# Gated convolution and windowed attention layer with sinks and RMS norms

A Trainium2 kernel in raw Bass, and a series of changes to it. Each change is traced through the code, then its result is given.

The kernel handles 2048 tokens in two halves, and for each half it normalises and transposes `x` into `hT_hi` and `hT_lo`, then runs eight feature tiles of projections, convolution, attention and gating. The tensor engine does the projections as three matmuls per slice over a rounded part and a remainder (`w_hi`, `w_lo`, `hT_hi`, `hT_lo`), while the scalar engine rounds, the vector engine subtracts and gates, and the GpSimd engine normalises probabilities and sums squares. The sync engine streams weights through a ring of three slots and stores the gated tiles to `mixed_dram`. A second phase loads token tiles back into `mix_raw`, splits them and the slices of `w_out` (`wo_early`, `wo_late`) in the same way, multiplies, adds the residual and applies the final norm. Each engine runs its own program, and counting semaphores such as `job_done`, `wo_hi_ready` and `mix_hi_ready` order all of it.

## The inputs

The reference program's inputs, by name, type and shape:

~~~text
x: float32 [1, 2048, 1024]
norm_in: float32 [1, 1024]
w_in: float32 [1, 1024, 6400]
conv_w: float32 [1, 3, 1024]
attn_sinks: float32 [1, 16]
norm_conv_out: float32 [1, 1024]
norm_attn_out: float32 [1, 1024]
w_out: float32 [1, 2048, 1024]
norm_final: float32 [1024]
~~~

## The kernel

This version passes the check below. Parts that the changes do not touch are left out, as marked.

~~~python
from contextlib import ExitStack
import concourse.bass as bass
from concourse import mybir
F32 = mybir.dt.float32
F32R = mybir.dt.float32r
I32 = mybir.dt.int32
ALU = mybir.AluOpType
ACT = mybir.ActivationFunctionType
P = 128
SEQ, D_MODEL = 2048, 1024
KT = D_MODEL // P
HEADS, KV_HEADS, HD = 16, 2, 64
TILES = D_MODEL // P
PER_KV = TILES // KV_HEADS
BLOCK = 128
HALVES = 2
HALF = SEQ // HALVES
CHUNK = 512
CHUNKS = HALF // CHUNK
HBLK = HALF // BLOCK
UNIT_BLK = 2
UNITS = HBLK // UNIT_BLK
XT = HALF // P
TT = SEQ // P
MIX_KT = 2 * TILES
EPS = 1e-5
MASKED = -1e30
QSCALE = HD ** -0.5
Q, C, U, B, GC, GA = range(6)
TILE_JOBS = 6
HALF_TILES = 2 + TILE_JOBS * TILES
AHEAD = 2
LOAD_AHEAD = 3
RING = 3
HALF_JOBS = HALF_TILES * CHUNKS
KV_JOBS = 2 * CHUNKS
ITER_JOBS = TILE_JOBS * CHUNKS
JOB_ORDER = [(Q, 0), (Q, 1), (C, 0), (C, 1), (U, 0), (U, 1),
             (B, 0), (GC, 0), (GA, 0), (B, 1), (GC, 1), (GA, 1)]
KV_ORDER = [(0, 0), (1, 0), (0, 1), (1, 1)]
SQUARE_STEPS = 4 * CHUNKS
VECTOR_STEPS = 17
NEWTON = 5
WO_RAW = 3
WO_EARLY = 8
GROUP_KT = 4
# ... lines 47 to 65 left out
BANK_USE = bank_uses()
def build(nc, x, norm_in, w_in, conv_w, sinks, gain_conv, gain_attn, w_out, norm_final, out):
    ctx, ctx_a, ctx_b = ExitStack(), ExitStack(), ExitStack()
    NH = D_MODEL // CHUNK
    with ctx:
        def sem(name):
            return ctx.enter_context(nc.semaphore(name))
        def sems(name, n):
            return [sem(f"{name}{i}") for i in range(n)]
        def sb(name, shape, dt=F32):
            return ctx_a.enter_context(nc.sbuf_tensor(name, shape, dt))
        def sb_b(name, shape, dt=F32):
            return ctx_b.enter_context(nc.sbuf_tensor(name, shape, dt))
        def pb(name, shape):
            return ctx.enter_context(nc.psum_tensor(name, shape, F32))
        mixed_dram = nc.dram_tensor("mixed", [TT, P, MIX_KT, P], F32, kind="Internal").ap()
        ident = ctx.enter_context(nc.sbuf_tensor("ident", [P, P], F32))
        ones = ctx.enter_context(nc.sbuf_tensor("ones", [P, 1], F32))
        mix_ssq = ctx.enter_context(nc.sbuf_tensor("mix_ssq", [P, 2, TT], F32))
        mix_root = ctx.enter_context(nc.sbuf_tensor("mix_root", [P, 2, TT], F32))
        mix_r = ctx.enter_context(nc.sbuf_tensor("mix_r", [P, 2, TT], F32))
        z_stat = ctx.enter_context(nc.sbuf_tensor("z_stat", [P, 2, 4], F32))
# ... lines 88 to 121 left out
        ROWMAX, MAX, NEGMAX, SINKDIFF, ROWSUM, SINKEXP = range(6)
# ... lines 123 to 138 left out
        ctx.callback(ctx_b.close)
        def wo_part(kt, part):
            return wo_early[:, kt, part, :] if kt < WO_EARLY else wo_late[:, kt - WO_EARLY, part, :]
        flat_out = out_bank[:].rearrange("p a h q -> p (a h q)")
# ... lines 143 to 203 left out
        def job_no(hf, it, j, ch):
            return hf * HALF_JOBS + KV_JOBS + ITER_JOBS * it + JOB_ORDER.index((j, ch))
        def kv_job_no(hf, tile, ch):
            return hf * HALF_JOBS + KV_ORDER.index((tile, ch))
        def bank_use(hf, it, j, ch):
            k = JOB_ORDER.index((j, ch))
            return BANK_USE["last", hf, k] if isinstance(it, int) else BANK_USE["tiles", hf] + k
        def job_slot(hf, it, j, ch):
            return bank_use(hf, it, j, ch) % RING
        def evac_count(hf, it, j, ch):
            count = bank_use(hf, it, j, ch) // RING + 1
            return count if isinstance(it, int) else count + ITER_JOBS // RING * it
        def tile_slot(hf, j):
            return (hf * HALF_TILES + 2 + j) % RING
        def tile_no(hf, it, j):
            return hf * HALF_TILES + 2 + TILE_JOBS * it + j
        def landed_count(hf, it, j):
            return 16 * ((hf * HALF_TILES + 2 + j) // RING + 1) + 16 * (TILE_JOBS // RING) * it
        def unit_no(hf, it, u):
            return hf * UNITS * TILES + u + UNITS * it
        def squares_count(hf, it):
            return hf + 1 + SQUARE_STEPS * (hf * TILES + it)
        def gated_count(hf, it, k):
            return 2 * CHUNKS * (hf * TILES + it) + k + 1
        def tiles_of_half(eng, run):
            with eng.Fori(0, PER_KV) as i4:
                run(i4 + 0, 0, i4)
            with eng.Fori(0, PER_KV - 1) as i4:
                run(PER_KV + i4, 1, i4)
            run(TILES - 1, 1, 0)
# ... lines 234 to 241 left out
        def x_turn_bank(hf, t, c):
            return x_bank[2 * (t % 2) + c] if hf == 0 else job_bank[BANK_USE["x", t, c] % RING][:]
        block = ctx.enter_context(nc.Block())
        @block.sync
        def _(sp):
            def load_x(n, load):
                if 2 <= load < XT + 2:
                    sp.wait_ge(x_turned, 2 * (load - 1))
                elif XT + 2 <= load < 2 * XT + 2:
                    sp.wait_ge(x_squared, load - 1)
                elif load >= 2 * XT + 2:
                    sp.wait_ge(x_turned, 2 * (load - XT - 1))
                sp.dma_start(x_sb[:, load % 2, :], x[n * P:(n + 1) * P, :]).then_inc(x_landed[load % 2], 16)
            def load_w(n):
                if n >= RING:
                    sp.wait_ge(w_ready, n - RING + 1)
                sp.dma_start(w_raw[:, n % RING, :, :].rearrange("p k c -> p (k c)"), w_in[n % HALF_TILES]
                             ).then_inc(w_landed[n % RING], 16)
# ... lines 260 to 274 left out
            for hf in range(HALVES):
                for n in range(LOAD_AHEAD, 2 + LOAD_AHEAD):
                    load_w(hf * HALF_TILES + n)
                def tile(it, g, i4):
# ... lines 279 to 282 left out
                    for j in range(TILE_JOBS):
# ... lines 284 to 288 left out
                        sp.dma_start(w_raw[:, slot, :, :].rearrange("p k c -> p (k c)"),
                                     w_in[source % HALF_TILES if last else source]).then_inc(w_landed[slot], 16)
                        if last and hf == 0:
                            for t in range(2 + 2 * j, 4 + 2 * j) if j < 3 else ():
                                load_x(XT + t, XT + t)
                            if j == 3:
                                load_x(XT, 2 * XT)
                                load_x(XT + 1, 2 * XT + 1)
                    if last and hf == 1:
                        for kt in range(WO_RAW):
                            load_wo(kt)
                    for k in range(2 * CHUNKS):
                        for t in {2: (2,), 3: (3, 4, 5)}.get(k, ()) if last and hf == 0 else ():
                            load_x(XT + t, 2 * XT + t)
                        sp.wait_ge(gated_ready, gated_count(hf, it, k))
                        ch, branch = k // 2, k % 2
                        t0 = (hf * CHUNKS + ch) * (CHUNK // P)
                        sp.dma_start(mixed_dram[t0:t0 + CHUNK // P, :, TILES * branch + it, :].rearrange(
                            "t p c -> p t c"), gated[:, ch, :].rearrange("p (t c) -> p t c", c=P)
                            ).then_inc(stored[ch], 16)
                        if last and hf == 1 and k == 0:
                            for ch in range(CHUNKS):
                                sp.wait_ge(stored[ch], 16 * (2 * TILES + 1))
                            load_mix(0, 0)
                            sp.wait_ge(scores_done, unit_no(HALVES, 0, 0))
                            load_mix(1, 1)
                    if last and hf == 0:
                        for t in range(6, XT):
                            load_x(XT + t, 2 * XT + t)
                def load_wo(kt):
                    if kt == 0:
                        sp.wait_ge(x_turned, 2 * TT)
                    if kt >= WO_RAW:
                        sp.wait_ge(wo_ready, kt - WO_RAW + 1)
                    sp.dma_start(wo_raw[:, kt % WO_RAW, :], w_out[kt]).then_inc(wo_landed[kt % WO_RAW], 16)
                def load_mix(p, t):
                    sp.dma_start(mix_raw[:, p].rearrange("q k c -> q (k c)"),
                                 mixed_dram[t].rearrange("q k c -> q (k c)")).then_inc(mix_landed[p], 16)
                def load_residual(p, t):
                    sp.dma_start(z[:, p, :], x[bass.ts(t, P), :]).then_inc(res_landed[p], 16)
                tiles_of_half(sp, tile)
            for kt in range(WO_RAW, MIX_KT):
                load_wo(kt)
                if kt == WO_EARLY:
                    for ch in range(CHUNKS):
                        sp.wait_ge(stored[ch], 16 * (2 * HALVES * TILES + 1))
                    sp.wait_ge(mix_summed, HALVES)
                    load_residual(0, 0)
                    load_residual(1, 1)
# ... lines 338 to 345 left out
        def _(pool):
# ... lines 347 to 367 left out
            for hf in range(HALVES):
# ... lines 369 to 372 left out
                def tile(it, g, i4):
                    def normalise(u):
                        pool.wait_ge(rinv_ready, unit_no(hf, it, u) + 1)
                        nc.gpsimd.tensor_tensor(
                            probs[:, u % 2].rearrange("p h b k -> p (h b) k"),
                            probs[:, u % 2].rearrange("p h b k -> p (h b) k"),
                            smax[:, u % 2, ROWSUM, :].unsqueeze(2).to_broadcast([P, 4, 2 * BLOCK]),
                            ALU.mult).then_inc(probs_ready, 1)
# ... lines 381 to 392 left out
                    normalise(3)
                    pool.wait_ge(attn_ready, unit_no(hf, it, 1) + 2)
                    add_squares(attn_y, ssq_attn, 0, 1)
                    pool.wait_ge(evacuated[job_slot(hf, it, B, 1)], evac_count(hf, it, B, 1))
                    add_squares(conv_y, ssq_conv, 1, 2)
                    pool.wait_ge(attn_ready, unit_no(hf, it, 3) + 2)
                    add_squares(attn_y, ssq_attn, 1, 3)
                tiles_of_half(pool, tile)
# ... lines 401 to 407 left out
        def _(act):
            def split_w(slot, landed, used):
                act.wait_ge(w_landed[slot], landed)
                if used is not None:
                    act.wait_ge(job_done, used)
                nc.scalar.activation(w_hi[:, slot], w_raw[:, slot], ACT.Copy).then_inc(w_hi_ready, 1)
            def square_x(t, n, load, junk):
                act.wait_ge(x_landed[load % 2], 16 * (load // 2 + 1))
                if n >= 1 and load < XT:
                    act.wait_ge(x_squared, n)
                nc.scalar.activation(junk, x_sb[:, load % 2, :], ACT.Square,
                                     accum_out=x_stat[:, t, 0:1]).then_inc(x_squared, 1)
            def h_hi(hf, t):
                n = hf * XT + t
                for c in range(2):
                    act.wait_ge(x_turned, 2 * n + c + 1)
                    nc.scalar.activation(hT_hi[:, 4 * c:4 * c + 4, t * P:(t + 1) * P],
                                         x_turn_bank(hf, t, c).rearrange("p (k c) -> p k c", c=P),
                                         ACT.Copy).then_inc(h_hi_ready, 1)
            def k_hi(hf, ch):
                slot = BANK_USE["kv", hf, 0, ch] % RING
                cols = slice((1 + 4 * ch) * BLOCK, (5 + 4 * ch) * BLOCK)
                act.wait_ge(job_done, kv_job_no(hf, 0, ch) + 1)
                if hf > 0 and ch == 0:
                    act.wait_ge(k_ready, (CHUNKS + 1) * hf)
                for g in range(KV_HEADS):
                    rows = slice(HD * g, HD * g + HD)
                    other = slice(HD * (1 - g), HD * (1 - g) + HD)
                    nc.scalar.activation(keys[rows, g, 0, cols], job_bank[slot][rows, :], ACT.Copy)
                    ins = nc.scalar.activation(keys[other, g, 0, cols], job_bank[slot][rows, :], ACT.Copy)
                ins.then_inc(k_hi_ready, 1)
            def v_copy(hf, ch):
                slot = BANK_USE["kv", hf, 1, ch] % RING
                act.wait_ge(job_done, kv_job_no(hf, 1, ch) + 1)
                nc.scalar.activation(vT[:, ch, :], job_bank[slot][:], ACT.Copy).then_inc(evacuated[slot], 1)
            def split_w_static(n, used=None):
                split_w(n % RING, 16 * (n // RING + 1), used)
            def round_mix(p, t, wait):
                act.wait_ge(mix_landed[p], 8 * (t - p) + 16)
                if wait:
                    act.wait_ge(tile_done, t - 1)
                nc.scalar.activation(mix_hi[:, p], mix_raw[:, p], ACT.Copy).then_inc(mix_hi_ready, 1)
            junk = attn_y[:].rearrange("p a b -> p (a b)")
            for hf in range(HALVES):
                if hf == 0:
                    def prepare(t):
                        square_x(t, t, t, junk)
                        act.wait_ge(x_var, t + 1)
                        nc.scalar.activation(x_stat[:, t, 2:3], x_stat[:, t, 1:2], ACT.Sqrt).then_inc(x_rooted, 1)
                        if t in (1, 2):
                            split_w_static(t - 1)
                    prepare(0)
                    prepare(1)
                    for t in range(4):
                        if t + 2 < XT:
                            prepare(t + 2)
                        h_hi(0, t)
                    k_hi(0, 0)
                    split_w_static(2)
                    prepare(6)
                    h_hi(0, 4)
# ... lines 469 to 484 left out
                for ch in range(CHUNKS):
                    act.wait_ge(v_turned, hf * CHUNKS + ch + 1)
                    nc.scalar.activation(vals[:, 1 + 4 * ch:5 + 4 * ch, :, 0, :],
                                         turn_bank[ch][:].rearrange("p (b g d) -> p b g d", g=KV_HEADS, d=HD),
                                         ACT.Copy).then_inc(v_hi_ready, 1)
                def tile(it, g, i4):
                    last = isinstance(it, int)
# ... lines 492 to 499 left out
                    def q_hi(ch):
                        act.wait_ge(job_done, job_no(hf, it, Q, ch) + 1)
                        bank = job_bank[job_slot(hf, it, Q, ch)]
                        cols = slice(ch * CHUNK, (ch + 1) * CHUNK)
# ... lines 504 to 506 left out
                    def copy_c(ch):
                        act.wait_ge(job_done, job_no(hf, it, C, ch) + 1)
                        slot = job_slot(hf, it, C, ch)
                        nc.scalar.activation(c_sb[:, ch, :], job_bank[slot][:], ACT.Copy).then_inc(evacuated[slot], 1)
                    def exps(u):
                        act.wait_ge(max_ready, unit_no(hf, it, u) + 1)
                        for c in range(4):
                            nc.scalar.activation(probs[:, u % 2, c // 2, c % 2, :],
# ... lines 515 to 519 left out
                    def pT_round(u):
                        act.wait_ge(pv_done, unit_no(hf, it, u) + 1)
                        act.wait_ge(probs_turned, unit_no(hf, it, u) + 3)
                        for b in range(UNIT_BLK):
                            nc.scalar.activation(pT_hi[:, b, :], turn_bank[b][:], ACT.Copy).then_inc(pT_hi_ready, 1)
                    def shift(u):
                        act.wait_ge(attn_ready, unit_no(hf, it, u) + 1)
                        act.wait_ge(pv_done, unit_no(hf, it, u) + 2)
                        nc.scalar.activation(o_shift[0:HD], out_bank[HD:P, :, 0, :], ACT.Copy)
                        nc.scalar.activation(o_shift[HD:P], out_bank[0:HD, :, 1, :], ACT.Copy).then_inc(shifted, 1)
                    def tanh_gate(j, ch):
                        if j == GC:
                            act.wait_ge(evacuated[job_slot(hf, it, B, ch)], evac_count(hf, it, B, ch))
                        else:
                            act.wait_ge(gated_ready, gated_count(hf, it, 2 * ch))
                        act.wait_ge(job_done, job_no(hf, it, j, ch) + 1)
                        nc.scalar.activation(tanh_sb[:, ch, :], job_bank[job_slot(hf, it, j, ch)][:], ACT.Tanh,
                                             scale=0.5).then_inc(tanh_ready, 1)
                    ahead = last and hf == 0
                    def square_next(*tokens):
                        for t in tokens if ahead else ():
                            square_x(t, XT + t, XT + t, x_sb[:, t % 2, :])
# ... lines 542 to 556 left out
                    if ahead:
                        act.wait_ge(x_var, XT + 1)
                        nc.scalar.activation(x_stat[:, :, 2:3], x_stat[:, :, 1:2], ACT.Sqrt).then_inc(x_rooted, 1)
                    shift(0)
                    pT_round(1)
                    tanh_gate(GC, 0)
                    exps(3)
                    tanh_gate(GA, 0)
                    shift(1)
                    pT_round(2)
                    split_next(4)
                    if ahead:
                        h_hi(1, 0)
                    tanh_gate(GC, 1)
                    split_next(5)
                    if ahead:
                        h_hi(1, 1)
                    shift(2)
                    pT_round(3)
                    if last and hf == HALVES - 1:
                        act.wait_ge(job_done, job_no(hf, it, GC, 1) + 1)
                        round_mix(0, 0, False)
                    tanh_gate(GA, 1)
                    if ahead:
                        h_hi(1, 2)
                        h_hi(1, 3)
                    shift(3)
                tiles_of_half(act, tile)
            def round_wo(kt):
                act.wait_ge(wo_landed[kt % WO_RAW], 16 * (kt // WO_RAW + 1))
                nc.scalar.activation(wo_part(kt, 0), wo_raw[:, kt % WO_RAW, :], ACT.Copy).then_inc(wo_hi_ready, 1)
            def finish(p, t):
                first, final = isinstance(t, int) and t == 0, isinstance(t, int) and t == TT - 1
                if first:
                    round_mix(0, 2, True)
                elif not final and not (isinstance(t, int) and t == 1):
                    round_mix(1 - p, t + 1, True)
                if first:
                    act.wait_ge(mix_var, 1)
                    nc.scalar.activation(mix_root[:], mix_ssq[:], ACT.Sqrt).then_inc(mix_rooted, 1)
                act.wait_ge(z_ready, t + 1)
                nc.scalar.activation(wo_raw[:, 0, :], z[:, p, :], ACT.Square, accum_out=z_stat[:, p, 0:1]
                                     ).then_inc(z_squared, 1)
                act.wait_ge(z_var, t + 1)
                nc.scalar.activation(z_stat[:, p, 2:3], z_stat[:, p, 1:2], ACT.Sqrt).then_inc(z_rooted, 1)
            act.wait_ge(job_done, HALVES * HALF_JOBS)
            for kt in range(MIX_KT):
                if kt == GROUP_KT:
                    round_mix(1, 1, False)
                if kt == WO_EARLY:
                    act.wait_ge(mix_summed, HALVES)
                    for ch in range(CHUNKS):
                        act.wait_ge(stored[ch], 16 * (2 * HALVES * TILES + 1))
                round_wo(kt)
            tiles_of_tokens(act, finish)
        @block.vector
        def _(dve):
            steps = [0]
            def link(ins):
                steps[0] += 1
                ins.then_inc(dve_step, 1)
                dve.wait_ge(dve_step, steps[0])
            def split_w(n, slot):
                dve.wait_ge(w_hi_ready, n + 1)
                nc.vector.tensor_tensor(w_lo[:, slot], w_raw[:, slot], w_hi[:, slot].bitcast(F32),
                                        ALU.subtract).then_inc(w_ready, 1)
            def newton(step, r, root, var):
                step(nc.vector.reciprocal(r, root))
                step(nc.vector.tensor_tensor(root, r, r, ALU.mult))
                step(nc.vector.tensor_tensor(root, root, var, ALU.mult))
                step(nc.vector.tensor_scalar(root, root, -0.5, 1.5, ALU.mult, ALU.add))
                step(nc.vector.tensor_tensor(r, r, root, ALU.mult))
            def variance(t, n, count):
                dve.wait_ge(x_squared, n)
                nc.vector.tensor_scalar(x_stat[:, t:t + count, 1:2], x_stat[:, t:t + count, 0:1],
                                        1.0 / D_MODEL, EPS, ALU.mult, ALU.add).then_inc(x_var, 1)
            def x_root(t, n, count):
                dve.wait_ge(x_rooted, n)
                newton(link, *(x_stat[:, t:t + count, i:i + 1] for i in (3, 2, 1)))
            def scale_x(hf, t):
                load = 2 * hf * XT + t
                dve.wait_ge(x_landed[load % 2], 16 * (load // 2 + 1))
                nc.vector.scalar_tensor_tensor(out=x_sb[:, load % 2, :], in0=x_sb[:, load % 2, :],
                                               scalar=x_stat[:, t, 3:4], in1=gain_in[:],
                                               op0=ALU.mult, op1=ALU.mult).then_inc(x_scaled, 1)
            def h_lo(hf, t):
                n = hf * XT + t
                for c in range(2):
                    dve.wait_ge(h_hi_ready, 2 * n + c + 1)
                    ins = nc.vector.tensor_tensor(hT_lo[:, 4 * c:4 * c + 4, t * P:(t + 1) * P],
                                                  x_turn_bank(hf, t, c).rearrange("p (k c) -> p k c", c=P),
                                                  hT_hi[:, 4 * c:4 * c + 4, t * P:(t + 1) * P].bitcast(F32),
                                                  ALU.subtract)
                    ins.then_inc(h_ready if hf == 0 else evacuated[BANK_USE["x", t, c] % RING], 1)
            def k_lo(hf, ch):
                use = BANK_USE["kv", hf, 0, ch]
                cols = slice((1 + 4 * ch) * BLOCK, (5 + 4 * ch) * BLOCK)
                dve.wait_ge(k_hi_ready, hf * CHUNKS + ch + 1)
                for g in range(KV_HEADS):
                    rows = slice(HD * g, HD * g + HD)
                    ins = nc.vector.tensor_tensor(keys[rows, g, 1, cols], job_bank[use % RING][rows, :],
                                                  keys[rows, g, 0, cols].bitcast(F32), ALU.subtract)
                ins.then_inc(evacuated[use % RING], 1)
                dve.wait_ge(evacuated[use % RING], use // RING + 1)
                for g in range(KV_HEADS):
                    rows = slice(HD * g, HD * g + HD)
                    other = slice(HD * (1 - g), HD * (1 - g) + HD)
                    ins = nc.vector.tensor_copy(keys[other, g, 1, cols], keys[rows, g, 1, cols].bitcast(F32))
                ins.then_inc(k_ready, 1)
            def mix_rest(p, t):
                dve.wait_ge(mix_hi_ready, t + 1)
                nc.vector.tensor_tensor(mix_lo[:, p], mix_raw[:, p], mix_hi[:, p].bitcast(F32), ALU.subtract
                                        ).then_inc(mix_ready, 1)
            dve.sem_inc(scores_read, 1)
            dve.sem_inc(pT_ready, 2)
            dve.sem_inc(attn_ready, 1)
            for ch in range(CHUNKS):
                dve.sem_inc(stored[ch], 16)
            dve.wait_ge(consts_landed, 16 * 5)
            for hf in range(HALVES):
                if hf == 0:
                    def prepare(t):
                        variance(t, t + 1, 1)
                        x_root(t, t + 1, 1)
                        scale_x(0, t)
                        if t in (1, 2):
                            split_w(t - 1, t - 1)
                    prepare(0)
                    prepare(1)
                    for t in range(4):
                        if t + 2 < XT:
                            prepare(t + 2)
# ... lines 689 to 705 left out
                else:
                    dve.wait_ge(pv_done, unit_no(hf, 0, 0) + 1)
                    nc.vector.tensor_copy(keys[:, :, :, 0:BLOCK], keys[:, :, :, HBLK * BLOCK:].bitcast(F32))
                    nc.vector.tensor_copy(vals[:, 0], vals[:, HBLK].bitcast(F32)).then_inc(k_ready, 1)
# ... lines 710 to 720 left out
                for ch in range(CHUNKS):
                    dve.wait_ge(v_hi_ready, hf * CHUNKS + ch + 1)
                    nc.vector.tensor_tensor(vals[:, 1 + 4 * ch:5 + 4 * ch, :, 1, :],
                                            turn_bank[ch][:].rearrange("p (b g d) -> p b g d", g=KV_HEADS, d=HD),
                                            vals[:, 1 + 4 * ch:5 + 4 * ch, :, 0, :].bitcast(F32),
                                            ALU.subtract).then_inc(v_ready, 1)
                if hf > 0:
                    dve.wait_ge(mix_summed, hf)
# ... lines 729 to 731 left out
                def tile(it, g, i4):
# ... lines 733 to 735 left out
                    def step(ins):
                        k[0] += 1
                        ins.then_inc(dve_step, 1)
                        dve.wait_ge(dve_step, base + k[0] + VECTOR_STEPS * i4)
                    def split_next(j):
                        if not (last and hf == HALVES - 1 and j + AHEAD >= TILE_JOBS):
                            split_w(tile_no(hf, it, j + AHEAD), tile_slot(hf, j + AHEAD))
                    def q_lo(ch):
# ... lines 744 to 750 left out
                        nc.vector.scalar_tensor_tensor(out=qs[0:HD, 1, cols], in0=bank[HD:P, :], scalar=QSCALE,
                                                       in1=qs[HD:P, 1, cols].bitcast(F32),
                                                       op0=ALU.mult, op1=ALU.subtract).then_inc(evacuated[slot], 1)
                    def maxima(u):
                        dve.wait_ge(bias_set, 4)
                        dve.wait_ge(scores_done, unit_no(hf, it, u) + 1)
                        dve.wait_ge(probs_turned, unit_no(hf, it, u) + 1)
                        dve.sem_inc(unit_begun, 1)
                        st = smax[:, u % 2]
# ... lines 760 to 765 left out
                        ins.then_inc(scores_read, 1)
                        dve.wait_ge(scores_read, unit_no(hf, it, u) + 2)
                        step(nc.vector.tensor_tensor(st[:, MAX, :], st[:, ROWMAX, :],
                                                     sink_now[:].rearrange("p h b -> p (h b)"), ALU.max))
                        nc.vector.tensor_scalar(st[:, NEGMAX, :], st[:, MAX, :], -1.0, None, ALU.mult)
                        nc.vector.tensor_tensor(st[:, SINKDIFF, :], sink_now[:].rearrange("p h b -> p (h b)"),
                                                st[:, MAX, :], ALU.subtract).then_inc(max_ready, 1)
                    def denominators(u):
                        st = smax[:, u % 2]
                        dve.wait_ge(exp_done, unit_no(hf, it, u) + 1)
                        step(nc.vector.tensor_tensor(st[:, SINKEXP, :], st[:, SINKEXP, :], st[:, ROWSUM, :],
                                                     ALU.add))
                        nc.vector.reciprocal(st[:, ROWSUM, :], st[:, SINKEXP, :]).then_inc(rinv_ready, 1)
                    def pT_rest(u):
                        for b in range(UNIT_BLK):
                            dve.wait_ge(pT_hi_ready, 2 * unit_no(hf, it, u) + b + 1)
                            nc.vector.tensor_tensor(pT_lo[:, b, :], turn_bank[b][:], pT_hi[:, b, :].bitcast(F32),
                                                    ALU.subtract).then_inc(pT_ready, 1)
                    def attn_out(u):
                        dve.wait_ge(shifted, unit_no(hf, it, u) + 1)
                        dve.wait_ge(squares_step, squares_count(hf, it))
                        ch, o = u // 2, (u % 2) * UNIT_BLK * BLOCK
                        cols = slice(o, o + UNIT_BLK * BLOCK)
                        for h in range(2):
                            rows = slice(HD * h, HD * h + HD)
                            ins = nc.vector.tensor_tensor(
                                attn_y[rows, ch, cols].rearrange("p (b q) -> p b q", q=BLOCK),
                                out_bank[rows, :, h, :], o_shift[rows], ALU.add)
                        ins.then_inc(attn_ready, 1)
                    def convolve(ch):
                        dve.wait_ge(evacuated[job_slot(hf, it, C, ch)], evac_count(hf, it, C, ch))
                        dve.wait_ge(job_done, job_no(hf, it, U, ch) + 1)
                        slot = job_slot(hf, it, U, ch)
                        o = ch * CHUNK
# ... lines 800 to 808 left out
                    def times_b(ch):
                        slot = job_slot(hf, it, B, ch)
                        dve.wait_ge(job_done, job_no(hf, it, B, ch) + 1)
                        dve.wait_ge(squares_step, squares_count(hf, it))
                        nc.vector.tensor_tensor(conv_y[:, ch, :], job_bank[slot][:], taps[:], ALU.mult
                                                ).then_inc(evacuated[slot], 1)
                        dve.wait_ge(evacuated[slot], evac_count(hf, it, B, ch))
                    def gate(j, ch):
                        slot = job_slot(hf, it, j, ch)
                        dve.wait_ge(tanh_ready, 2 * CHUNKS * (hf * TILES + it) + 2 * ch + (j - GC) + 1)
                        nc.vector.scalar_tensor_tensor(out=tanh_sb[:, ch, :], in0=tanh_sb[:, ch, :], scalar=1.0,
                                                       in1=job_bank[slot][:], op0=ALU.add, op1=ALU.mult
                                                       ).then_inc(evacuated[slot], 1)
                        dve.wait_ge(evacuated[slot], evac_count(hf, it, j, ch))
                    def apply_gate(y, branch, ch):
                        dve.wait_ge(stored[ch], 16 * (2 * (hf * TILES + it) + branch + 1))
                        nc.vector.scalar_tensor_tensor(out=gated[:, ch, :], in0=y[:, ch, :],
                                                       scalar=gains[:, branch, bass.ds(it, 1)],
                                                       in1=tanh_sb[:, ch, :], op0=ALU.mult, op1=ALU.mult
                                                       ).then_inc(gated_ready, 1)
# ... lines 829 to 858 left out
                    attn_out(1)
                    dve.wait_ge(attn_ready, unit_no(hf, it, 1) + 2)
                    apply_gate(attn_y, 1, 0)
                    pT_rest(2)
# ... lines 863 to 865 left out
                        x_root(0, XT + 1, XT)
                        k[0] += NEWTON
                        steps[0] = base_steps
                        scale_x(1, 0)
                        scale_x(1, 1)
                    times_b(1)
                    split_next(4)
                    if ahead:
                        h_lo(1, 0)
                        scale_x(1, 2)
                    gate(GC, 1)
                    apply_gate(conv_y, 0, 1)
                    split_next(5)
                    if ahead:
                        h_lo(1, 1)
                        scale_x(1, 3)
                    attn_out(2)
                    pT_rest(3)
                    if last and hf == HALVES - 1:
                        mix_rest(0, 0)
                    gate(GA, 1)
                    if ahead:
                        h_lo(1, 2)
                        scale_x(1, 4)
                        h_lo(1, 3)
                        scale_x(1, 5)
                    attn_out(3)
                    dve.wait_ge(attn_ready, unit_no(hf, it, 3) + 2)
                    apply_gate(attn_y, 1, 1)
                    step(nc.vector.tensor_scalar(bias[:], bias[:], 0.5, None, ALU.mult))
                    assert k[0] == VECTOR_STEPS + (NEWTON if ahead else 0)
                    if last:
                        steps[0] += k[0]
                    else:
                        steps[0] += VECTOR_STEPS * (PER_KV - g)
                tiles_of_half(dve, tile)
            for kt in range(MIX_KT):
                if kt == GROUP_KT:
                    mix_rest(1, 1)
                if kt == WO_EARLY:
                    dve.wait_ge(mix_summed, HALVES)
                    nc.vector.tensor_copy(mix_ssq[:, :, XT:TT],
                                          flat_out[:, 0:2 * XT].rearrange("p (s t) -> p s t", s=2)
                                          ).then_inc(mix_read, 1)
                dve.wait_ge(wo_hi_ready, kt + 1)
                nc.vector.tensor_tensor(wo_part(kt, 1), wo_raw[:, kt % WO_RAW, :], wo_part(kt, 0).bitcast(F32),
                                        ALU.subtract).then_inc(wo_ready, 1)
            base_b = steps[0]
            def finish(p, t):
                first, final = isinstance(t, int) and t == 0, isinstance(t, int) and t == TT - 1
                k = [NEWTON if not first else 0]
                def step(ins):
                    k[0] += 1
                    ins.then_inc(dve_step, 1)
                    dve.wait_ge(dve_step, base_b + k[0] + (NEWTON + 2) * t)
                if not final and not (isinstance(t, int) and t < 2):
                    mix_rest(1 - p, t + 1)
                if first:
                    dve.wait_ge(mix_read, HALVES)
                    nc.vector.tensor_scalar(mix_ssq[:], mix_ssq[:], 1.0 / D_MODEL, EPS, ALU.mult, ALU.add
                                            ).then_inc(mix_var, 1)
                    dve.wait_ge(mix_rooted, 1)
                    newton(step, mix_r[:], mix_root[:], mix_ssq[:])
                dve.wait_ge(tile_done, t + 1)
                dve.wait_ge(res_landed[p], 8 * (t - p) + 16)
                for s in range(2):
                    for h in range(NH):
                        cols = slice(h * CHUNK, (h + 1) * CHUNK)
                        ins = nc.vector.scalar_tensor_tensor(
                            out=z[:, p, cols], in0=mix_bank[p][s][h], scalar=mix_r[:, s, bass.ds(t, 1)],
                            in1=z[:, p, cols], op0=ALU.mult, op1=ALU.add)
                    if s == 0:
                        step(ins)
                ins.then_inc(z_ready, 1)
                if first:
                    mix_rest(0, 2)
                dve.wait_ge(z_squared, t + 1)
                nc.vector.tensor_scalar(z_stat[:, p, 1:2], z_stat[:, p, 0:1], 1.0 / D_MODEL, EPS,
                                        ALU.mult, ALU.add).then_inc(z_var, 1)
                dve.wait_ge(z_rooted, t + 1)
                newton(step, z_stat[:, p, 3:4], z_stat[:, p, 2:3], z_stat[:, p, 1:2])
                if first:
                    dve.wait_ge(gain_landed, 16)
                nc.vector.scalar_tensor_tensor(out=z[:, p, :], in0=z[:, p, :], scalar=z_stat[:, p, 3:4],
                                               in1=gain_final[:], op0=ALU.mult, op1=ALU.mult
                                               ).then_inc(y_ready, 1)
                step(nc.vector.tensor_copy(z_stat[:, p, 0:1], z_stat[:, p, 3:4]))
                assert k[0] == 2 * NEWTON + 2
            tiles_of_tokens(dve, finish)
        @block.tensor
        def _(pe):
# ... lines 957 to 959 left out
            def job(slot, bank, ch):
                cols = slice(ch * CHUNK, (ch + 1) * CHUNK)
                for kt in range(KT):
                    for n, (w, h) in enumerate(((w_hi, hT_hi), (w_hi, hT_lo), (w_lo, hT_hi))):
                        ins = nc.tensor.matmul(job_bank[bank][:], w[:, slot, kt, :], h[:, kt, cols],
                                               start=(kt == 0 and n == 0), stop=(kt == KT - 1 and n == 2))
                ins.then_inc(job_done, 1)
            def turn_x(hf, t):
                n, load = hf * XT + t, 2 * hf * XT + t
# ... lines 969 to 991 left out
            def sum_squares(half):
                pe.wait_ge(squares_step, squares_count(half, TILES))
                pe.wait_ge(attn_ready, unit_no(half + 1, 0, 0) + 1)
                for s, ssq in enumerate((ssq_conv, ssq_attn)):
                    for t in range(XT):
# ... lines 997 to 1000 left out
            for hf in range(HALVES):
# ... lines 1002 to 1010 left out
                for ch in range(CHUNKS):
                    use = BANK_USE["kv", hf, 1, ch]
                    pe.wait_ge(evacuated[use % RING], use // RING + 1)
                    pe.wait_ge(pT_ready, 2 * unit_no(hf, 0, 0) + 2)
                    for b in range(CHUNK // BLOCK):
                        ins = nc.tensor.transpose(turn_bank[ch][:, b * P:(b + 1) * P],
                                                  vT[:, ch, b * BLOCK:(b + 1) * BLOCK], ident[:])
                    ins.then_inc(v_turned, 1)
                def tile(it, g, i4):
                    last = isinstance(it, int)
                    def project(j, ch):
                        if ch == 0:
                            pe.wait_ge(w_ready, tile_no(hf, it, j) + 1)
                        slot = job_slot(hf, it, j, ch)
                        pe.wait_ge(evacuated[slot], evac_count(hf, it, j, ch) - 1)
                        job(tile_slot(hf, j), slot, ch)
                    def scores(u):
                        pe.wait_ge(k_ready, CHUNKS * (hf + 1) + hf)
                        pe.wait_ge(v_ready, CHUNKS * (hf + 1))
                        pe.wait_ge(evacuated[job_slot(hf, it, Q, u // 2)], evac_count(hf, it, Q, u // 2))
                        pe.wait_ge(scores_read, unit_no(hf, it, u) + 1)
                        for h in range(2):
                            for b in range(UNIT_BLK):
                                blk = UNIT_BLK * u + b
                                for part in range(2):
                                    ins = nc.tensor.matmul(
                                        score_bank[h][:, b, :], qs[:, h, blk * BLOCK:(blk + 1) * BLOCK],
                                        keys[:, g, part, blk * BLOCK:(blk + 2) * BLOCK],
                                        start=(part == 0), stop=(part == 1))
                        ins.then_inc(scores_done, 1)
                    def turn(u):
                        pe.wait_ge(probs_ready, unit_no(hf, it, u) + 1)
                        pe.wait_ge(pT_ready, 2 * unit_no(hf, it, u) + 2)
                        for b in range(UNIT_BLK):
                            for kb in range(2):
# ... lines 1046 to 1051 left out
                    def weigh(u):
                        pe.wait_ge(pT_ready, 2 * unit_no(hf, it, u) + 4)
                        pe.wait_ge(attn_ready, unit_no(hf, it, u) + 1)
                        if u == 0 and hf > 0:
                            pe.wait_ge(mix_read, hf)
# ... lines 1057 to 1109 left out
            def first_pair():
                for slot in range(RING):
                    uses = BANK_USE["last", HALVES - 1, ITER_JOBS - 1] + 1
                    pe.wait_ge(evacuated[slot], (uses - 1 - slot) // RING + 1)
                pe.wait_ge(scores_read, unit_no(HALVES, 0, 0) + 1)
                for g in range(MIX_KT // GROUP_KT + 1):
                    for p in (1, 0):
# ... lines 1117 to 1120 left out
                        if (p, g) == (1, 1):
                            pe.wait_ge(pT_ready, 2 * unit_no(HALVES, 0, 0) + 2)
                        for kt in range(GROUP_KT * (g - p), GROUP_KT * (g - p + 1)):
                            if p == 0:
# ... lines 1125 to 1143 left out
def kernel(x, norm_in, w_in, conv_w, attn_sinks, norm_conv_out, norm_attn_out, w_out, norm_final):
# ... lines 1145 to 1165 left out
    args = [nc.dram_tensor(n, list(a.shape), F32, kind="ExternalInput").ap() for n, a in arrays.items()]
    out = nc.dram_tensor("out", [SEQ, D_MODEL], F32, kind="ExternalOutput").ap()
# ... lines 1168 to 1171 left out
~~~

## The check

Each version is built for the chip and then run in the instruction-level simulator with its race detector on. The run must end, and the outputs must be finite and agree with the reference within bounds. A version can fail by a data race (a PSUM bank conflict among them), a semaphore race, a deadlock, NaN or inf, wrong values, a read of memory that it has not written, or a refusal by the build. The simulator fills memory that was never written with NaN and refuses most reads of bytes that still belong to an earlier tile.

## Change 1, to the kernel above

~~~diff
--- before.py
+++ after.py
@@ -599,8 +599,7 @@
                                      ).then_inc(z_squared, 1)
                 act.wait_ge(z_var, t + 1)
                 nc.scalar.activation(z_stat[:, p, 2:3], z_stat[:, p, 1:2], ACT.Sqrt).then_inc(z_rooted, 1)
-            act.wait_ge(job_done, HALVES * HALF_JOBS)
-            for kt in range(MIX_KT):
+            for kt in range(1, MIX_KT):
                 if kt == GROUP_KT:
                     round_mix(1, 1, False)
                 if kt == WO_EARLY:
~~~

The scalar engine's wait on `job_done` for `HALVES * HALF_JOBS` is removed, and its `round_wo` loop now starts at `kt` 1 instead of 0. Two things are to be checked: whether every byte of `wo_early` that `round_wo` writes is past its last use by the projection jobs, and whether `wo_hi_ready` and `wo_part(kt, 0)` supply what the vector loop takes for each `kt`.

`job` increments `job_done` on its last matmul, and a half has `HALF_JOBS` = 50 × 2 = 100 jobs, so the removed wait asked for 200. In the last tile `tanh_gate(GA, 1)` already holds the scalar engine until `job_no(hf, it, j, ch) + 1` = 100 + 4 + 84 + 11 + 1 = 200. The Trainium skill's TensorE page states that matmuls complete in program order, so the projections are done with their operands before any `round_wo`. The first place holds.

The loop now calls `round_wo` for 1 to 15. The function is defined after `tiles_of_half(act, tile)`, so no tile can call it, and `wo_part(0, 0)`, which is `wo_early[:, 0, 0, :]`, is never filled.

The vector loop still starts at `kt` 0 with `dve.wait_ge(wo_hi_ready, kt + 1)`. `round_wo(1)` supplies that one increment, and the subtraction then reads slice 0 of `wo_early`, which holds no weights. A chip would subtract leftover bytes. The 15 increments also fall short of the 16 that `kt` 15 asks for, but `kt` 0 comes first.

Verdict: it reads memory that it has not written, or goes out of bounds.

Result: the version read memory that it had not written, or went out of bounds.

~~~text
RuntimeError: Attempt to read data for sbuf tensor wo_early (id: 45) accessed memory that's potentially conflicting with
  - hT_hi (line 76, 
~~~

## Change 2, to the kernel above

~~~diff
--- before.py
+++ after.py
@@ -447,6 +447,9 @@
                 if wait:
                     act.wait_ge(tile_done, t - 1)
                 nc.scalar.activation(mix_hi[:, p], mix_raw[:, p], ACT.Copy).then_inc(mix_hi_ready, 1)
+            def round_wo(kt):
+                act.wait_ge(wo_landed[kt % WO_RAW], 16 * (kt // WO_RAW + 1))
+                nc.scalar.activation(wo_part(kt, 0), wo_raw[:, kt % WO_RAW, :], ACT.Copy).then_inc(wo_hi_ready, 1)
             junk = attn_y[:].rearrange("p a b -> p (a b)")
             for hf in range(HALVES):
                 if hf == 0:
@@ -577,6 +580,9 @@
                         act.wait_ge(job_done, job_no(hf, it, GC, 1) + 1)
                         round_mix(0, 0, False)
                     tanh_gate(GA, 1)
+                    if last and hf == HALVES - 1:
+                        act.wait_ge(job_done, HALVES * HALF_JOBS)
+                        round_wo(0)
                     if ahead:
                         h_hi(1, 2)
                         h_hi(1, 3)
@@ -588,19 +594,17 @@
             def finish(p, t):
                 first, final = isinstance(t, int) and t == 0, isinstance(t, int) and t == TT - 1
                 if first:
+                    act.wait_ge(mix_var, 1)
+                    nc.scalar.activation(mix_root[:], mix_ssq[:], ACT.Sqrt).then_inc(mix_rooted, 1)
                     round_mix(0, 2, True)
                 elif not final and not (isinstance(t, int) and t == 1):
                     round_mix(1 - p, t + 1, True)
-                if first:
-                    act.wait_ge(mix_var, 1)
-                    nc.scalar.activation(mix_root[:], mix_ssq[:], ACT.Sqrt).then_inc(mix_rooted, 1)
                 act.wait_ge(z_ready, t + 1)
                 nc.scalar.activation(wo_raw[:, 0, :], z[:, p, :], ACT.Square, accum_out=z_stat[:, p, 0:1]
                                      ).then_inc(z_squared, 1)
                 act.wait_ge(z_var, t + 1)
                 nc.scalar.activation(z_stat[:, p, 2:3], z_stat[:, p, 1:2], ACT.Sqrt).then_inc(z_rooted, 1)
-            act.wait_ge(job_done, HALVES * HALF_JOBS)
-            for kt in range(MIX_KT):
+            for kt in range(1, MIX_KT):
                 if kt == GROUP_KT:
                     round_mix(1, 1, False)
                 if kt == WO_EARLY:
@@ -667,6 +671,10 @@
                 dve.wait_ge(mix_hi_ready, t + 1)
                 nc.vector.tensor_tensor(mix_lo[:, p], mix_raw[:, p], mix_hi[:, p].bitcast(F32), ALU.subtract
                                         ).then_inc(mix_ready, 1)
+            def wo_rest(kt):
+                dve.wait_ge(wo_hi_ready, kt + 1)
+                nc.vector.tensor_tensor(wo_part(kt, 1), wo_raw[:, kt % WO_RAW, :], wo_part(kt, 0).bitcast(F32),
+                                        ALU.subtract).then_inc(wo_ready, 1)
             dve.sem_inc(scores_read, 1)
             dve.sem_inc(pT_ready, 2)
             dve.sem_inc(attn_ready, 1)
@@ -889,6 +897,8 @@
                         scale_x(1, 4)
                         h_lo(1, 3)
                         scale_x(1, 5)
+                    if last and hf == HALVES - 1:
+                        wo_rest(0)
                     attn_out(3)
                     dve.wait_ge(attn_ready, unit_no(hf, it, 3) + 2)
                     apply_gate(attn_y, 1, 1)
@@ -899,7 +909,7 @@
                     else:
                         steps[0] += VECTOR_STEPS * (PER_KV - g)
                 tiles_of_half(dve, tile)
-            for kt in range(MIX_KT):
+            for kt in range(1, MIX_KT):
                 if kt == GROUP_KT:
                     mix_rest(1, 1)
                 if kt == WO_EARLY:
@@ -907,9 +917,7 @@
                     nc.vector.tensor_copy(mix_ssq[:, :, XT:TT],
                                           flat_out[:, 0:2 * XT].rearrange("p (s t) -> p s t", s=2)
                                           ).then_inc(mix_read, 1)
-                dve.wait_ge(wo_hi_ready, kt + 1)
-                nc.vector.tensor_tensor(wo_part(kt, 1), wo_raw[:, kt % WO_RAW, :], wo_part(kt, 0).bitcast(F32),
-                                        ALU.subtract).then_inc(wo_ready, 1)
+                wo_rest(kt)
             base_b = steps[0]
             def finish(p, t):
                 first, final = isinstance(t, int) and t == 0, isinstance(t, int) and t == TT - 1
~~~

Both engines' work on `w_out` slice 0 moves into the last tile through `round_wo(0)` and `wo_rest(0)`, and the scalar `finish` takes `mix_root` before `round_mix(0, 2, True)`. Two things are to be checked: whether the bytes of `wo_part(0, 0)` and `wo_part(0, 1)` are free at that point, and whether `mix_var` can arrive without the `mix_hi_ready` increment now behind it.

`job` reads `w_hi`, `w_lo`, `hT_hi` and `hT_lo` and increments `job_done` once; two halves make 200 jobs, and the last is `(GA, 1)` of the last tile. `round_wo(0)` stands behind `act.wait_ge(job_done, HALVES * HALF_JOBS)`, the same wait that the kernel above puts before its `round_wo` loop, so `wo_part(0, 0)` is written after the last projection. `wo_rest(0)` waits for `wo_hi_ready` 1, which that copy raises, so `wo_part(0, 1)` follows. `load_wo(0)` is issued before the last tile's stores, `tanh_gate(GA, 1)` just ahead already waits for those 200 jobs, and `shift(3)`, which `attn_out(3)` needs, sits behind `round_wo(0)` on the scalar engine, so no circle forms. Both loops continue from 1, and the counts still end at 16.

At `t` 0 the vector `finish` skips its leading `mix_rest` and raises `mix_var` after `mix_read`. Its earlier `mix_hi_ready` waits are 1 and 2, met by `round_mix(0, 0, False)` and `round_mix(1, 1, False)`. The third count is asked for by `mix_rest(0, 2)`, which comes after `z_ready`. `round_mix(0, 2, True)` keeps its wait for `tile_done` 1 before it overwrites `mix_hi[:, 0]`.

Verdict: it passes the check.

Result: the version passed the check.

## Change 3, to the kernel above

~~~diff
--- before.py
+++ after.py
@@ -306,12 +306,10 @@
                         sp.dma_start(mixed_dram[t0:t0 + CHUNK // P, :, TILES * branch + it, :].rearrange(
                             "t p c -> p t c"), gated[:, ch, :].rearrange("p (t c) -> p t c", c=P)
                             ).then_inc(stored[ch], 16)
-                        if last and hf == 1 and k == 0:
+                        if last and hf == 1 and k == 2:
                             for ch in range(CHUNKS):
                                 sp.wait_ge(stored[ch], 16 * (2 * TILES + 1))
                             load_mix(0, 0)
-                            sp.wait_ge(scores_done, unit_no(HALVES, 0, 0))
-                            load_mix(1, 1)
                     if last and hf == 0:
                         for t in range(6, XT):
                             load_x(XT + t, 2 * XT + t)
~~~

In the last tile of the second half, `load_mix(0, 0)` moves from after store `k == 0` to after store `k == 2`, and the `scores_done` wait with `load_mix(1, 1)` is removed. Two things are to be checked: whether `gated_ready` reaches the count for `k == 2` without needing `round_mix(0, 0, False)`, and whether `mix_raw[:, 1]` and `mix_landed[1]` receive token tile 1 before `round_mix(1, 1, False)`.

Store `k` 2 waits for `gated_count(hf, it, k)` = 4 × 15 + 2 + 1 = 63, raised by `apply_gate(conv_y, 0, 1)`. That needs `gate(GC, 1)`, hence `tanh_gate(GC, 1)`, which precedes `round_mix(0, 0, False)` on the scalar engine. The `stored[ch]` waits ask for 272: the initial 16 and sixteen stores of the first half. `load_mix(0, 0)` is therefore issued, and the first place holds.

`round_mix(1, 1, False)` waits for `mix_landed[1]` at 8 × 0 + 16 = 16, and the load that raised it is gone. The scalar engine parks there at `kt` 4, after `round_wo(0)` to `round_wo(3)`, with `mix_hi_ready` at 1.

The vector engine subtracts slices 0 to 3, bringing `wo_ready` to 4, then parks in `mix_rest(1, 1)`, which asks for `mix_hi_ready` 2. The sync engine issues `load_wo(3)` to `load_wo(6)` on counts 1 to 4 and parks in `load_wo(7)`, which asks for `wo_ready` 5. Scalar waits for a load from sync, sync for vector, and vector for scalar, so the circle is closed.

Verdict: it deadlocks.

Result: the version deadlocked.

~~~text
DeadlockException: Deadlock detected!
simulate(): machine quiescent with 22 timeline(s) still parked — deadlock:
  core 0 I-2033: parked on SemWait { wait: SyncWait { sync_type: semaphore, id: 107, ant_name: Some("mix_landed1"), wait_mode: sem_ge_imm, wait_value: Some(16), wait_reg: None }, receive_overhead_ns: 8 }
  core 0 I-2035: parked on DeviceAcquire { device: Engine { engine: Activation, component: WAIT_STAGE }, role: OTHER, parts: DeviceParts { mask: 65535, mode: 0 } }
  core 0 I-2037: parked on DeviceAcquire { device: Engine { engine: Activation, component: WAIT_STAGE }, role: OTHER, parts: DeviceParts { mask: 65535, mode: 0 } }
  core 0 I-2039: parked on DeviceAcquire { device: Engine { engine: Activation, component: WAIT_STAGE }, role: OTHER, parts: DeviceParts { mask: 65535, mode: 0 } }
[cut]
~~~
